# A change to a kernel

A Trainium2 kernel in raw Bass. Each change is traced through the code before it is run; then its result is given, and at the end why.

## The inputs

From the reference program:

~~~python
D_MODEL = 1024
BATCH = 1
SEQ = 512
DEPTH = 2
MEM_LEN = 256
GRID_W = 64
CHUNK = 128
Q_BLOCK = 128
EPS = 1e-6
GM_GROUPS = 4
GM_GROUP_DIM = 128
GM_WIDTH = GM_GROUPS * GM_GROUP_DIM
HEAD_DIM = 64
N_Q_HEADS = 8
N_KV_HEADS = 2
Q_PER_KV = N_Q_HEADS // N_KV_HEADS
ATT_WIDTH = N_Q_HEADS * HEAD_DIM
KV_WIDTH = N_KV_HEADS * HEAD_DIM
ROPE_THETA = 10000.0
MIX_WIDTH = GM_WIDTH + ATT_WIDTH
IN_WIDTH = 2 * GM_WIDTH + ATT_WIDTH + 2 * KV_WIDTH
SPLITS = (GM_WIDTH, 2 * GM_WIDTH, 2 * GM_WIDTH + ATT_WIDTH, 2 * GM_WIDTH + ATT_WIDTH + KV_WIDTH)
X_HEADS = 4
X_HEAD_DIM = D_MODEL // X_HEADS
N_EXPERTS = 16
EC_FACTOR = 2
EXPERT_FF = 1024
PLE_DIM = 256
N_EVEN = (DEPTH + 1) // 2
N_ODD = DEPTH // 2
RWKV_HEADS = 8
RWKV_HEAD_DIM = 64
RWKV_WIDTH = RWKV_HEADS * RWKV_HEAD_DIM
DECAY_RANK = 64
ICLR_RANK = 64
GATE_RANK = 128
RWKV_SHIFT_COLS = 3 * RWKV_WIDTH + DECAY_RANK + ICLR_RANK
RWKV_COLS = RWKV_SHIFT_COLS + GATE_RANK
RWKV_GN_EPS = 64e-5
HYENA_COLS = 3 * HYENA_WIDTH
def setup_inputs(seed=0):
    out = dict(first_inputs(seed))
    for name, value in second_inputs(seed + 1).items():
        if name != "x":
            out[name + "_2"] = value
    return out
def setup_inputs(seed=0):
    import zlib
    import numpy as np
    out = dict(_drawn_inputs(seed))
    spreads = {}
    factors = {'xattn_norm_g': 4.101,
     'mem_norm_g': 3.825,
     'rwkv_w_up_2': 2.758,
     'rwkv_a0_2': 6.008,
     'rwkv_ln_w_2': 8.0,
     'rwkv_ln_b_2': 8.0,
     'hy_f_freq_2': 2.73,
     'na_norm_2': 8.0,
     'na_q_g_2': 8.0,
     'na_k_g_2': 8.0,
     'na_rpb_2': 8.0,
     'ffn_norm_2': 4.071,
     'ffn_conv_b_2': 4.104,
     'ple_norm_2': 150.154}
    for name, (base, spread) in spreads.items():
        noise = np.random.default_rng([zlib.crc32(name.encode()), seed]).standard_normal(out[name].shape)
        drawn = base * np.exp(spread * noise) if base else spread * noise
        out[name] = jnp.asarray(drawn.astype(out[name].dtype))
    for name, factor in factors.items():
        out[name] = (out[name] * factor).astype(out[name].dtype)
    return out
~~~

## The kernel

This version passes the check below. Parts that the changes do not touch are left out, as marked.

~~~python
import math
from dataclasses import dataclass
from contextlib import ExitStack, contextmanager
import numpy as np
import concourse.bass as bass
from concourse import mybir
F32 = mybir.dt.float32
F32R = mybir.dt.float32r
U32 = mybir.dt.uint32
ALU = mybir.AluOpType
ACT = mybir.ActivationFunctionType
AX_X = mybir.AxisListType.X
P = 128
# ... lines 14 to 16 left out
TT = T // P
BANK = 512
EPS = 1e-6
GRID_W = 64
MEM = 256
HEAD = 64
HALF = 64
# ... lines 24 to 34 left out
class Ring:
    def __init__(self, nc, ctx, pieces, slots, lent):
        tile = ctx.enter_context(nc.sbuf_tensor("weight_ring", [P, slots, KT * SLOT_COLS], F32))
        self.landed = [ctx.enter_context(nc.semaphore(f"weights_landed{i}")) for i in range(slots + lent)]
        self.used = ctx.enter_context(nc.semaphore("weights_used"))
        self.begun = ctx.enter_context(nc.semaphore("first_weights_landed"))
        self.second_landed = [ctx.enter_context(nc.semaphore(f"second_half_landed{i}")) for i in range(slots + lent)]
# ... lines 42 to 60 left out
        src, n, _ = self.pieces[0]
        to, src = (a.rearrange("p (k n) -> p k n", n=n)[:, :, cols] for a in (self.tiles[0][:, 0:src.shape[1]], src))
# ... lines 63 to 107 left out
        src, cols, _ = self.pieces[i]
# ... lines 109 to 114 left out
class Core:
    made = 0
    def sbuf(self, ctx, name, shape, dtype=F32):
        self.made += 1
        return ctx.enter_context(self.nc.sbuf_tensor(f"{name}_{self.made}", shape, dtype))
@contextmanager
def stage(nc, *sems):
    with ExitStack() as ctx:
        out = [ctx.enter_context(nc.semaphore(s)) for s in sems]
        with nc.Block(no_gpsimd_drain=True) as block:
            yield block, out
        for s in out:
            nc.sync.sem_clear(s)
def linker(eng, sem):
    count = [0]
    def link(ins):
        count[0] += 1
        ins.then_inc(sem, 1)
        eng.wait_ge(sem, count[0])
        return ins
    return link
def piece_shapes(rows, cols, tall=KT * P, wide=SLOT_COLS):
    return [(r, min(tall, rows - r), c, min(wide, cols - c)) for c in range(0, cols, wide) for r in range(0, rows, tall)]
def col_pieces(flat, rows, cols, tall=KT * P, wide=SLOT_COLS):
# ... lines 139 to 149 left out
class Job:
    def __init__(self, src, rows, outs_of, evac, engine, n_tok=T, gain=None, norm=None, made_by=None, wait_made=None,
# ... lines 152 to 154 left out
        self.src, self.rows, self.outs_of, self.evac, self.engine = src, rows, outs_of, evac, engine
        self.n_tok, self.gain, self.norm, self.made_by, self.wait_made = n_tok, gain, norm, made_by, wait_made
        self.lag, self.after, self.tall, self.made_at = lag, after or {}, tall, made_at
# ... lines 158 to 160 left out
    def __init__(self, src, tiles, inv_n, n_tok=T, by_token=False, gain=None, square_at=0, spread_at=0, root_at=None,
                 made_by=None, wait_made=None, keep=None, weight=None, eps=0):
        self.keep, self.weight, self.eps = keep, weight, eps
        self.src, self.tiles, self.inv_n, self.n_tok, self.by_token = src, list(tiles), inv_n, n_tok, by_token
# ... lines 165 to 173 left out
class Chain:
# ... lines 175 to 178 left out
    def __init__(self, K, ctx, jobs, norms, sems, slots=9, banks=8):
        self.K, self.ring, self.jobs, self.norms, self.slots, self.banks = K, K.ring, jobs, norms, slots, banks
# ... lines 181 to 226 left out
        block, holder = 0, [-1] * self.BLOCKS
# ... lines 228 to 371 left out
        link = linker(act, self.alink)
# ... lines 373 to 419 left out
    def vector(self, dve):
        link = linker(dve, self.dlink)
# ... lines 422 to 448 left out
        def root(norm):
            row, col = self.roots(norm)
            dve.wait_ge(self.rooted, norm.n + 1)
            dve.reciprocal(row, row).then_inc(self.inverse, 1)
# ... lines 453 to 475 left out
        link = linker(pool, self.plink)
# ... lines 477 to 569 left out
def chain(K, make, *names, first=None, then=None, slots=9, banks=8):
    nc = K.nc
    with ExitStack() as ctx:
        block, sems = ctx.enter_context(stage(nc, *Chain.SEMS, *names))
# ... lines 574 to 602 left out
        ins = pe.matmul(to[:, 2 * t:2 * t + 2], src[:, t * P:(t + 1) * P], K.ones_head[:, 0:P:HALF], start=True, stop=True)
    return ins
def head_norms(K, parts, fold=False, load=None):
# ... lines 606 to 610 left out
    with ExitStack() as ctx:
        sq = K.sbuf(ctx, "squares", [P, 2 * QUAD, T])
        rows = K.sbuf(ctx, "root_rows", [P, 2, T])
        inv = K.sbuf(ctx, "inverse_roots", [P, quads, TT, QUAD, 2])
        block, (squared, summed, rooted, turned, inverse, spread, scaled) = ctx.enter_context(stage(
            nc, "squared", "squares_summed", "roots_ready", "roots_turned", "inverse_roots_ready", "roots_spread", "scaled"))
# ... lines 617 to 623 left out
        def _(act):
# ... lines 625 to 629 left out
            def root(g):
                folded = fold and items[g * QUAD][2] == 0
                act.wait_ge(summed, g + 1)
                if g >= 2:
                    act.wait_ge(turned, g - 1)
                act.activation(rows[:, g % 2, :], K.psum[:, SUMS + g % 2, :], ACT.Sqrt,
                               bias=K.eps[:, 4:5] if folded else K.eps[:, 0:1],
                               scale=1.0 if folded else 1.0 / HEAD).then_inc(rooted, 1)
# ... lines 638 to 643 left out
        def _(pe):
# ... lines 645 to 653 left out
            def turn(g):
# ... lines 655 to 659 left out
                ins.then_inc(turned, 1)
# ... lines 661 to 674 left out
        def _(dve):
            for g in range(quads):
                dve.wait_ge(turned, g + 1)
                cols = K.psum[:, TURN + g % 2, :].rearrange("p (t i j) -> p t i j", t=TT, i=QUAD)
                dve.reciprocal(inv[:, g], cols[:, :, :, 0:LANES:LANES // 2]).then_inc(inverse, 1)
# ... lines 680 to 684 left out
def attention(K, heads, n_keys, q_of, k_of, v_of, out_of, scale, window=False):
# ... lines 686 to 690 left out
    with ExitStack() as ctx:
        prob = K.sbuf(ctx, "probs", [P, 3, n_keys])
        probT = K.sbuf(ctx, "probs_t", [P, 2, n_s, T])
        scored = K.sbuf(ctx, "biased_scores", [P, 3, n_keys]) if window else None
        st = K.sbuf(ctx, "softmax_stats", [P, 3, 4])
# ... lines 696 to 705 left out
        def _(sp):
            K.ring.feed(sp, 0)
            if window:
# ... lines 709 to 711 left out
                for h in range(nh):
                    if h >= 2:
                        sp.wait_ge(exp_done, TT * (h - 1))
# ... lines 715 to 719 left out
        def _(pe):
            def score(i):
                h, qt = divmod(i, TT)
                if i >= 3:
                    pe.wait_ge(exp_done, i - 2)
                for k in range(n_k):
                    ins = pe.matmul(ps_s(i), q_of(h, k, qt), k_of(h, k), start=k == 0, stop=k == n_k - 1)
                ins.then_inc(scores, 1)
            def turn(i):
                pe.wait_ge(prob_ready, i + 1)
                if i >= 2:
                    pe.wait_ge(turned_kept, i - 1)
                for s in range(n_s):
                    ins = pe.transpose(ps_t(i)[:, s * P:(s + 1) * P], prob[:, i % 3, s * P:(s + 1) * P], K.ident)
                ins.then_inc(turned, 1)
            def out(h):
                pe.wait_ge(turned_kept, TT * (h + 1))
                for d in range(n_d):
                    p0, o = base(h), n_d * h + d
                    if o >= 3:
                        pe.wait_ge(out_kept, o - 2)
# ... lines 741 to 743 left out
                    ins.then_inc(out_ready, 1)
# ... lines 745 to 753 left out
        def keep(dve, h):
            for d in range(n_d):
                dve.wait_ge(out_ready, n_d * h + d + 1)
# ... lines 757 to 760 left out
                dve.tensor_copy(out_of(h, d), src).then_inc(out_kept, 1)
        @block.vector
        def _(dve):
            link = linker(dve, dlink)
            def row_max(i):
                b = i % 3
                dve.wait_ge(scores, i + 1)
                src = ps_s(i)
                if window:
                    h, qt = divmod(i, TT)
# ... lines 771 to 776 left out
                dve.tensor_scalar(st[:, b, 1:2], st[:, b, 0:1], -scale, None, ALU.mult).then_inc(nmax_ready, 1)
            row_max(0)
            for i in range(n):
# ... lines 780 to 782 left out
                dve.wait_ge(exp_done, i + 1)
                link(dve.reciprocal(st[:, b, 3:4], st[:, b, 2:3]))
                dve.tensor_scalar(prob[:, b, :], prob[:, b, :], st[:, b, 3:4], None, ALU.mult)\
                    .then_inc(prob_ready, 1)
# ... lines 787 to 790 left out
        def _(act):
            def copy(i):
                act.wait_ge(turned, i + 1)
                h, qt = divmod(i, TT)
                if h >= 2 and qt == 0:
                    act.wait_ge(out_ready, n_d * (h - 1))
                act.copy(probT[:, h % 2, :, qt * P:(qt + 1) * P], ps_t(i).rearrange("p (s q) -> p s q", q=P))\
                    .then_inc(turned_kept, 1)
            def exponential(i):
                b = i % 3
                act.wait_ge(nmax_ready, i + 1)
                if i >= 3:
                    act.wait_ge(turned, i - 2)
                src = scored[:, b, :] if window else ps_s(i)
                act.activation(prob[:, b, :], src, ACT.Exp, bias=st[:, b, 1:2], scale=scale,
                               accum_out=st[:, b, 2:3]).then_inc(exp_done, 1)
# ... lines 807 to 822 left out
def paired_attention(K, pairs, q_of, k_of, v_of, out_of, roots):
    nc = K.nc
    n = pairs * TT
    with ExitStack() as ctx:
        prob = K.sbuf(ctx, "probs", [P, 3, 2, T])
        probT = K.sbuf(ctx, "probs_t", [P, 2, 2, TT, T])
        st = K.sbuf(ctx, "softmax_stats", [P, 3, 8])
        (block, (scores, dlink, nmax_ready, exp_done, prob_ready, turned, turned_kept, out_ready, out_kept)) = \
            ctx.enter_context(stage(nc, "scores_ready", "dve_link", "neg_max_ready", "exp_done", "probs_ready",
                                    "probs_turned", "turned_kept", "output_ready", "output_kept"))
        MAX, NMAX, SUM, INV = (slice(2 * i, 2 * i + 2) for i in range(4))
# ... lines 834 to 838 left out
        def _(pe):
            def score(j):
                p, qt = divmod(j, TT)
                if j >= 2:
                    pe.wait_ge(exp_done, 2 * (j - 1))
                for a in range(2):
                    ins = pe.matmul(K.psum[:, 2 * (j % 2) + a, :], q_of(p, a, qt), k_of(p, a), start=True, stop=True)
                ins.then_inc(scores, 1)
            def turn(j):
                if j:
                    pe.wait_ge(turned_kept, j)
                for a in range(2):
                    pe.wait_ge(prob_ready, 2 * j + a + 1)
                    for s in range(TT):
                        ins = pe.transpose(K.psum[:, 4 + a, s * P:(s + 1) * P], prob[:, j % 3, a, s * P:(s + 1) * P], K.ident)
                ins.then_inc(turned, 1)
            def out(j):
                p, qt = divmod(j, TT)
                mine = slice(qt * P, (qt + 1) * P)
                pe.wait_ge(turned_kept, j + 1)
                if p >= 2 and qt == 0:
                    pe.wait_ge(out_kept, p - 1)
# ... lines 861 to 864 left out
                if qt == TT - 1:
                    ins.then_inc(out_ready, 1)
# ... lines 867 to 876 left out
        def _(dve):
            link = linker(dve, dlink)
            def row_max(j):
                b = j % 3
                dve.wait_ge(scores, j + 1)
                link(dve.reduce_max(st[:, b, MAX], score_banks(j), AX_X))
                p, qt = divmod(j, TT)
                dve.tensor_tensor(st[:, b, NMAX], st[:, b, MAX], roots[:, 1, p, qt, :], ALU.mult).then_inc(nmax_ready, 1)
            def keep(p):
                dve.wait_ge(out_ready, p + 1)
                src = K.psum[:, 6 + p % 2, :]
                dve.tensor_copy(out_of(p), src).then_inc(out_kept, 1)
            row_max(0)
            row_max(1)
            for j in range(n):
                b = j % 3
                dve.wait_ge(exp_done, 2 * (j + 1))
                link(dve.reciprocal(st[:, b, INV], st[:, b, SUM]))
                for a in range(2):
                    dve.tensor_scalar(prob[:, b, a, :], prob[:, b, a, :], st[:, b, 6 + a:7 + a], None, ALU.mult)\
                        .then_inc(prob_ready, 1)
# ... lines 898 to 903 left out
        def _(act):
            def exponential(j):
                b = j % 3
                act.wait_ge(nmax_ready, j + 1)
                if j >= 3:
                    act.wait_ge(turned, j - 2)
                for a in range(2):
                    src = K.psum[:, 2 * (j % 2) + a, :]
                    act.activation(prob[:, b, a, :], src, ACT.Exp, bias=st[:, b, 2 + a:3 + a],
                                   scale=roots[:, 0, j // TT, j % TT, a:a + 1],
                                   accum_out=st[:, b, 4 + a:5 + a]).then_inc(exp_done, 1)
            def copy(j):
                p, qt = divmod(j, TT)
                act.wait_ge(turned, j + 1)
                if p >= 2 and qt == 0:
                    act.wait_ge(out_ready, p - 1)
# ... lines 920 to 922 left out
                ins.then_inc(turned_kept, 1)
# ... lines 924 to 939 left out
def gate_and_heads(K, l, u, v, values, vv, qk, q_root, gate_gain, q_gain, k_gain, scale):
    nc = K.nc
    with ExitStack() as ctx:
# ... lines 943 to 947 left out
        st = K.sbuf(ctx, "gate_stats", [P, 3, TT])
# ... lines 949 to 965 left out
        def _(act):
# ... lines 967 to 969 left out
            act.activation(st[:, 1, :], st[:, 0, :], ACT.Sqrt, bias=K.eps[:, 0:1], scale=1.0 / 512).then_inc(v_root, 1)
# ... lines 971 to 974 left out
            act.activation(roots[:, :, :, :].rearrange("p i t h -> p (i t h)"), K.psum[:, SUMS, 0:10 * TT], ACT.Sqrt,
                           bias=K.eps[:, 0:1], scale=1.0 / HEAD).then_inc(root, 1)
            act.wait_ge(turned, 1)
            link(act.copy(vv[:, :, :], K.psum[:, MIX + 3, :].rearrange("p (t f) -> p t f", f=P)))
        @block.tensor
        def _(pe):
            for t in range(TT):
                ins = pe.transpose(K.psum[:, MIX + 3, t * P:(t + 1) * P], values[:, t * P:(t + 1) * P], K.ident)
            ins.then_inc(turned, 1)
# ... lines 984 to 1011 left out
        def _(dve):
# ... lines 1013 to 1019 left out
            for t in range(TT):
                dve.tensor_scalar(v[:, t, :], v[:, t, :], st[:, 2, t:t + 1], None, ALU.mult).then_inc(v_normed, 1)
# ... lines 1022 to 1039 left out
            dve.reciprocal(roots[:, :, :, :], roots[:, :, :, :]).then_inc(inverse, 1)
# ... lines 1041 to 1053 left out
def first_half(K, l):
    nc = K.nc
    c = lambda name, n: K.cols(name, l, n)
    with ExitStack() as ctx:
        both = K.sbuf(ctx, "branches", [P, KT, T])
        u, att, o = both[:, 0:4, :], both[:, 4:8, :], both
        with ExitStack() as inner:
# ... lines 1061 to 1089 left out
            rows = lambda h_: slice(HALF * (h_ % 2), HALF * (h_ % 2) + HALF)
# ... lines 1091 to 1130 left out
class Experts:
    GATE, UP, TURN, ROWS, MISC = 0, 1, 2, 3, 4
    GROUP = 4
    def __init__(self, K, ctx, l, both):
        nc = K.nc
        self.K, self.l, self.both, self.ring = K, l, both, K.ring
        NE = N_EXPERTS
# ... lines 1138 to 1142 left out
    def turned(self, k):
# ... lines 1144 to 1156 left out
        K = self.K
# ... lines 1158 to 1190 left out
    def run(self):
        K, nc, ring = self.K, self.K.nc, self.K.ring
        NE, GROUP = N_EXPERTS, self.GROUP
        W = GROUP * CAP
        psum = K.psum
        with ExitStack() as ctx:
# ... lines 1197 to 1201 left out
            st = K.sbuf(ctx, "router_stats", [P, 6, TT])
            rows = K.sbuf(ctx, "affinities_t", [NE, T])
# ... lines 1204 to 1219 left out
            (block, (squared, summed, rooted, logits_done, logits_kept, logits_turned, x_turned, hi_kept, lo_kept, nmax,
                     exps, affs, affs_turned, places_made, places_turned, gathers, dlink, misc_ready, misc_free,
                     gate_kept, hid_ready, hid_turned, hid_t_kept, y_hi_kept, y_kept, ones_made, landed, columns_made, selector_made, last_ready)) = ctx.enter_context(stage(
                nc, "last_squared", "squares_summed", "roots_ready", "logits_done", "logits_kept", "logits_turned",
                "last_turned", "last_hi_kept", "last_lo_kept", "neg_max_ready", "exps_done", "affinities_ready",
                "affinities_turned", "places_made", "places_turned", "gathers_made", "dve_link", "misc_ready",
                "misc_free", "gate_kept", "hidden_ready", "hidden_turned", "hidden_t_kept", "rows_hi_kept", "rows_kept", "ones_made", "tables_landed", "final_columns_made", "selector_made", "last_tiles_ready"))
# ... lines 1227 to 1237 left out
            def _(pool):
                pool.memset(ones_row[:, :], 1.0).then_inc(ones_made, 1)
                pool.tensor_copy(selector[:, :], K.ident[0:NE, 0:NE]).then_inc(selector_made, 1)
# ... lines 1241 to 1244 left out
            def _(pe):
# ... lines 1246 to 1252 left out
                def pick(c, k):
# ... lines 1254 to 1256 left out
                    for t in range(TT):
                        for m, part in enumerate((self.hi, self.lo)):
# ... lines 1259 to 1271 left out
                def spread_places(e):
                    b = bank()
                    pe.matmul(psum[:, b, :], selector[:, e:e + 1].to_broadcast([NE, P]), place[:, :], start=True, stop=True)\
# ... lines 1275 to 1287 left out
                def turn_hidden(e):
                    pe.wait_ge(hid_ready, e + 1)
                    for j in range(4):
                        ins = pe.transpose(psum[:, self.TURN, j * P:(j + 1) * P], hid[:, j * P:(j + 1) * P], K.ident)
# ... lines 1292 to 1308 left out
                def put_back(e, d):
# ... lines 1310 to 1313 left out
                    for m, part in enumerate((y_hi, y_lo)):
# ... lines 1315 to 1320 left out
                def carry(n):
                    d, half, b = kept_here[n]
                    pe.matmul(psum[:, b, :], K.ident, K.x[:, 4 * half + d, :], start=True, stop=False)
                def last_put_back(d, half, b):
                    mine = slice(HALF * half, HALF * half + HALF)
                    for m, part in enumerate((y_hi, y_lo)):
# ... lines 1327 to 1332 left out
                for t in range(TT):
                    for m, of in enumerate((self.total, square)):
# ... lines 1335 to 1338 left out
                for t in range(TT):
                    ins = pe.transpose(psum[:, 3, t * NE:(t + 1) * NE], rows[:, t * P:(t + 1) * P], K.ident[0:NE, 0:NE])
                ins.then_inc(logits_turned, 1)
                pe.wait_ge(affs, 1)
                for t in range(TT):
                    ins = pe.transpose(psum[0:NE, 2, t * P:(t + 1) * P], aff[:, t, :], K.ident)
                ins.then_inc(affs_turned, 1)
                pe.wait_ge(places_made, 1)
                for t in range(TT):
                    ins = pe.transpose(psum[:, 1, t * NE:(t + 1) * NE], place[:, t * P:(t + 1) * P].bitcast(F32), K.ident[0:NE, 0:NE])
# ... lines 1349 to 1365 left out
                for e in range(NE):
                    c, j = divmod(e, GROUP)
# ... lines 1368 to 1404 left out
            def _(act):
                act.activation(square[:, :], K.x[:, KT - 1, :], ACT.Square).then_inc(squared, 1)
                act.wait_ge(summed, 1)
                act.activation(st[:, 0, :], psum[:, 4, 0:TT], ACT.Sqrt, bias=K.eps[:, 0:1], scale=1.0 / D).then_inc(rooted, 1)
# ... lines 1409 to 1413 left out
                for t in range(TT):
                    act.activation(aff[:, t, :], psum[:, 3, t * NE:(t + 1) * NE], ACT.Exp, bias=st[:, 3, t:t + 1],
                                   scale=st[:, 1, t:t + 1], accum_out=st[:, 4, t:t + 1]).then_inc(exps, 1)
                for e in range(NE):
                    c, j = divmod(e, GROUP)
# ... lines 1419 to 1426 left out
                for n, (d, half, b) in enumerate(kept_here):
# ... lines 1428 to 1430 left out
            def _(dve):
                link = linker(dve, dlink)
# ... lines 1433 to 1447 left out
                def gather_of(c):
                    at = place_t[:, :, c * GROUP:(c + 1) * GROUP].rearrange("p t (e o) -> p t e o", o=1)
                    ids = places[:, 1:].rearrange("p (o s) -> p o s", o=1)
                    for t in range(TT):
                        dve.tensor_tensor(gather[:, t, :].rearrange("p (e s) -> p e s", s=CAP),
                                          at[:, t].to_broadcast([P, GROUP, CAP]), ids.to_broadcast([P, GROUP, CAP]),
# ... lines 1454 to 1463 left out
                dve.tensor_copy(rows[:, :], psum[0:NE, 7, :]).then_inc(logits_kept, 1)
                self.split_lo(dve, KT - 2).then_inc(lo_kept, 1)
                dve.wait_ge(rooted, 1)
                link(dve.reciprocal(st[:, 1, :], st[:, 0, :]))
                dve.wait_ge(logits_turned, 1)
                link(dve.reduce_max(st[:, 2, :], psum[:, 3, 0:TT * NE].rearrange("p (t e) -> p t e", e=NE), AX_X))
                dve.scalar_tensor_tensor(out=st[:, 3, :], in0=st[:, 2, :], scalar=-1.0, in1=st[:, 1, :], op0=ALU.mult,
# ... lines 1471 to 1474 left out
                link(dve.reciprocal(st[:, 5, :], st[:, 4, :]))
                per_token = lambda i: st[:, i, :].rearrange("p (t o) -> p t o", o=1).to_broadcast([P, TT, NE])
# ... lines 1477 to 1481 left out
                link(dve.tensor_copy(rows[:, :], psum[0:NE, 2, :]))
                for _ in range(CAP // 8):
                    link(dve.max(best[:, :], rows[:, :]))
                    link(dve.match_replace(rows[:, :], best[:, :], rows[:, :], -1.0))
                link(dve.tensor_scalar(place[:, :], rows[:, :], 0.0, None, ALU.is_lt))
# ... lines 1487 to 1499 left out
                for e in range(NE):
                    c, j = divmod(e, GROUP)
# ... lines 1502 to 1536 left out
def over_chunks(ap):
    return ap.unsqueeze(1).to_broadcast([P, NCH, HALF])
def chunks(ap):
    return ap.rearrange("p (n t) -> p n t", n=NCH)
def rwkv_low_rank(K, z, wa, sg, tmp, rest):
    with stage(K.nc, "mixed_ready", "dve_link", "act_link", "resets_made") as (block, (mixed, dlink, alink, made)):
# ... lines 1543 to 1553 left out
        def _(dve):
            link = linker(dve, dlink)
# ... lines 1556 to 1572 left out
class Early:
    def __init__(self, K, hp, z, wa, lora, rest, x, w, norms, together):
        self.K, self.hp, self.z, self.wa, self.lora, self.x, self.w, self.norms = K, hp, z, wa, lora, x, w, norms
# ... lines 1576 to 1605 left out
    def gate(self, act, d, bank):
        for a, (slot, bias) in enumerate(((XQ, "rwkv_w0_2"), (XA, "rwkv_a0_2"))):
# ... lines 1608 to 1649 left out
def rwkv_early(K, early):
    with stage(K.nc, *Early.PART_1, *Early.PART_2) as (block, sems):
# ... lines 1652 to 1686 left out
def rwkv_operands(K, hp, x, w, eC, bonus, norms):
# ... lines 1688 to 1694 left out
    with stage(nc, "inverse_norms", "norms_spread", "exps_ready", "unit_keys_ready", "decays_taken", "rates_ready",
               "bonus_ready", "values_turned", "dve_link", "pool_link", "act_link") as (block, (
                   inverse, spread, exps, unit, taken, rates, bon, turned, dlink, plink, alink)):
# ... lines 1698 to 1701 left out
        def _(pe):
# ... lines 1703 to 1715 left out
            for ins in last:
                ins.then_inc(turned, 1)
        @block.scalar
        def _(act):
# ... lines 1720 to 1723 left out
            for d in range(2):
                act.wait_ge(turned, 2)
                link(act.copy(w[d][:, VT, :], K.psum[:, 1 + d, :]))
        @block.vector
        def _(dve):
            link = linker(dve, dlink)
            dve.tensor_scalar(norms[:, 0], norms[:, 0], 1e-12, None, ALU.max).then_inc(inverse, 1)
            dve.wait_ge(inverse, 1)
            dve.reciprocal(norms[:, 1], norms[:, 0]).then_inc(inverse, 1)
# ... lines 1733 to 1762 left out
def rwkv_chunk_matrices(K, w):
    nc = K.nc
    ops = [(BTT, BETA, None, None), (AT, BETA, KAPPA, "strict"), (R1, BETA, RHO, "upto"),
           (T_INV, KAPPA, BETA, "turned"), (GT, GAMMA, None, None), (BT, GAMMA, KAPPA, "strict"),
# ... lines 1767 to 1769 left out
    with stage(nc, "products_ready", "kept_dve", "kept_act", "dve_link", "level_masked") as (block, (
            ready, kept, akept, dlink, masked)):
# ... lines 1772 to 1775 left out
        def _(pe):
            for i, (_, a, b, _) in enumerate(ops):
# ... lines 1778 to 1791 left out
        def _(act):
            for i, (slot, _, _, _) in enumerate(ops):
# ... lines 1794 to 1799 left out
        def _(dve):
            link = linker(dve, dlink)
            done = 0
            for i, (slot, _, _, kind) in enumerate(ops):
                for d in range(2):
# ... lines 1805 to 1807 left out
                    mask = {"strict": (M_LT, M_GT), "upto": (M_LE, M_GE), "turned": (M_GT, M_LT)}[kind][d]
                    dve.scalar_tensor_tensor(out=chunks(w[d][:, Y_MAT if kind == "turned" else slot, :]),
# ... lines 1810 to 1813 left out
                    if kind == "turned":
# ... lines 1815 to 1827 left out
def rwkv_inverses(K, w, early):
    with stage(K.nc, "level_masked", "y_ready", "y_kept", "t_updates_ready", "t_updated", "u_updates_ready",
               "u_updated", "u_begun", "dve_link", *Early.PART_1) as (block, (
                   masked, y_ready, y_kept, t_upd, t_updated, u_upd, u_updated, u_begun, dlink, *sems)):
# ... lines 1832 to 1887 left out
        def _(dve):
            link = linker(dve, dlink)
# ... lines 1890 to 1906 left out
def rwkv_states(K, w, eC, y, early):
    nc = K.nc
    with ExitStack() as ctx:
        w1 = K.sbuf(ctx, "state_reads", [P, 2, HALF])
        state = [w[d][:, T_INV, 0:2 * HALF].rearrange("p (s c) -> p s c", s=2) for d in range(2)]
        block, (zeroed, w1_ready, w1_kept, sa_ready, sa_kept, s_ready, s_kept, y_ready, y_link, *sems) = ctx.enter_context(
            stage(nc, "states_zeroed", "w1_ready", "w1_kept", "sa_ready", "sa_kept", "s_ready", "s_kept", "y_ready", "y_link",
# ... lines 1914 to 1931 left out
        def _(pe):
            rows = lambda h: slice(HALF * h, HALF * h + HALF)
            at = lambda d, step: slice(order[d][step] * HALF, (order[d][step] + 1) * HALF)
            def read_values(step):
                def op(d, h):
                    r, s = rows(h), at(d, step)
                    return pe.matmul(K.psum[r, d, 0:HALF], w[d][r, BT, s], w[d][r, VT, s], start=True, stop=False)
                return op
            def read_state(step):
                def op(d, h):
                    r, s = rows(h), at(d, step)
# ... lines 1943 to 1945 left out
            def solve(step):
                def op(d, h):
                    r, s = rows(h), at(d, step)
                    return pe.matmul(K.psum[r, 2 + d, 0:HALF], w[d][r, U_INV, s], w1[r, d, :], start=True, stop=True)
                return op
            def update_known(step):
                def op(d, h):
                    r, s = rows(h), at(d, step)
# ... lines 1954 to 1957 left out
            def update_solved(step):
                def op(d, h):
                    r, s = rows(h), at(d, step)
# ... lines 1961 to 1963 left out
            def output_known(step):
                def op(d, h):
                    r, s = rows(h), at(d, step)
# ... lines 1967 to 1970 left out
            def output_solved(step):
                def op(d, h):
                    r, s = rows(h), at(d, step)
# ... lines 1974 to 2027 left out
def rwkv_finish(K, y, bonus, g_up, sg, tmp, gated):
    inv = 1.0 / HEAD
    with ExitStack() as ctx:
        scale = K.sbuf(ctx, "group_scales", [P, 4, TT, 2])
        block, (means, centred, var, root, inverse, spread, gates, dlink, squared, signal_gated) = ctx.enter_context(stage(
            K.nc, "means_ready", "centred", "variances_ready", "roots_ready", "inverse_roots_ready", "roots_spread",
            "gates_ready", "dve_link", "squared", "signal_gated"))
# ... lines 2035 to 2065 left out
        def _(dve):
            link = linker(dve, dlink)
# ... lines 2068 to 2072 left out
            dve.reciprocal(scale[:, :, :, :], scale[:, :, :, :]).then_inc(inverse, 1)
# ... lines 2074 to 2094 left out
        lora, g_up, K.resets = spare[:, 0:2, :], spare[:, 2, :], spare[:, 3, :]
# ... lines 2096 to 2130 left out
        o, src = self.to(m), self.raw[:, m % 3, :]
        dve.wait_ge(self.centred, m + 1)
        link(dve.scalar_tensor_tensor(out=o[:, 1:T], in0=src[:, 0:T - 1], scalar=self.w[0][:, m:m + 1], in1=o[:, 1:T],
                                      op0=ALU.mult, op1=ALU.add))
# ... lines 2135 to 2143 left out
def filtered_signal(K, x0, v, pack, out):
    nc = K.nc
    with ExitStack() as ctx:
# ... lines 2147 to 2155 left out
        st = K.sbuf(ctx, "signal_by_token", [P, TT, 512])
# ... lines 2157 to 2161 left out
        block, (dft_landed, idft_landed, decay_landed, turned, kept, product, reduced, sines, made, decayed, squared, added,
                added_kept, folded, differed, ready, even_kept, odd_kept, products_made, summed, root, biased, sums_ready,
                dlink) = ctx.enter_context(stage(
# ... lines 2165 to 2167 left out
                    "signal_biased", "result_ready", "dve_link"))
# ... lines 2169 to 2185 left out
        def _(pe):
# ... lines 2187 to 2196 left out
            def transform(i):
                of, f, a = transforms[i]
                src = st if of == SIGNAL else (decay, taps[:, TT:, :])[a]
# ... lines 2200 to 2230 left out
            for t in range(TT):
                odd, j = divmod(t, 2)
                for c in range(4):
                    src = halves_of_tokens(v[:, c, :])[:, odd, j * P:(j + 1) * P]
                    ins = pe.transpose(K.psum[:, t, c * P:(c + 1) * P], src, K.ident)
                ins.then_inc(turned, 1)
# ... lines 2237 to 2263 left out
        def _(act):
# ... lines 2265 to 2273 left out
            for t in range(TT):
                act.wait_ge(turned, t + 1)
                act.copy(st[:, t, :], K.psum[:, t, :]).then_inc(kept, 1)
# ... lines 2277 to 2283 left out
            for c in range(4):
                act.activation(v[:, c, :], v[:, c, :], ACT.Copy, scale=K.cols("hy_bias_2", 0, 4)[:, c:c + 1])\
                    .then_inc(biased, 1)
# ... lines 2287 to 2294 left out
        def _(dve):
            link = linker(dve, dlink)
# ... lines 2297 to 2349 left out
            for m, t in enumerate((0, 2, 1, 3)):
# ... lines 2351 to 2363 left out
            link(dve.reciprocal(scale[:, 1, :], scale[:, 0, :]))
            dve.wait_ge(biased, 4)
# ... lines 2366 to 2374 left out
def ffn_jobs(K, ctx, l, hidden, made_by, centred, convolved, gelu_done, multiplied):
# ... lines 2376 to 2379 left out
    def centre(C, i, act, link):
        g, j = divmod(i, 4)
        C.kept(act, up, i)
        if i >= 6:
            g_old, j_old = divmod(i - 6, 4)
# ... lines 2385 to 2390 left out
    def multiply(C, i, dve, link):
        for m in conv.ripe(i):
            conv.sides(m, dve, link)
            g, j = divmod(m, 4)
# ... lines 2395 to 2406 left out
def embedding_jobs(K, l, p, pp, g, down, gate_done, embedded):
    proj = Job(lambda k: p[:, k, :], 256, [columns_of(D)], lambda i, act, ps, link, r: act.copy(pp[:, i, :], ps),
               lambda i: "act", wait_made=lambda C, eng, k: eng.wait_ge(K.p_landed, 16 * (l + 1)))
    def sigmoid(C, i, act, link):
        C.kept(act, gate, i)
        act.activation(g[:, i, :], g[:, i, :], ACT.Sigmoid).then_inc(gate_done, 1)
    def embed(C, i, dve, link):
        dve.wait_ge(gate_done, i + 1)
        C.kept(dve, proj, i)
        link(dve.tensor_tensor(g[:, i, :], pp[:, i, :], g[:, i, :], ALU.mult))
        dve.tensor_tensor(K.x[:, i, :], K.x[:, i, :], g[:, i, :], ALU.add).then_inc(embedded, 1)
    norm = Norm(stream(K), range(KT), 1.0 / D, made_by=lambda k: (down, k))
    gate = Job(stream(K), D, [feature(), feature()],
               lambda i, dve, ps, link, r: dve.tensor_tensor(g[:, i, :], ps, r[0], ALU.mult), lambda i: "dve",
               gain=K.cols("ple_norm_2", l, KT), norm=norm, made_by=norm.made_by,
               after={"act": sigmoid, "dve": embed})
    return [proj, gate], norm
def by_columns(a):
    return a.rearrange("p (c r) -> p r c", c=GRID_W)
def by_rows(a):
    return a.rearrange("p (r c) -> p c r", c=GRID_W)
def load_bias(K, sp, table, landed, p):
    sp.dma_start(table[:, p % 2], K.dram["na_bias"][p].rearrange("q (c a k) -> q c a k", c=2, a=2)).then_inc(landed[p % 2], 16)
def near_attention(K, q, k, v, table, landed, pairs=8):
    nc = K.nc
    n = pairs * TT
    W = 2 * P
    rows = lambda a: slice(HALF * a, HALF * a + HALF)
    key_tiles = lambda qt: (qt, qt + 1) if qt < TT - 1 else (0, TT - 1)
    with ExitStack() as ctx:
# ... lines 2437 to 2445 stand in the diff
            K.ring.feed(sp, 0)
            for p in range(2, pairs):
                sp.wait_ge(biased, 2 * TT * (p - 1))
                load_bias(K, sp, table, landed, p)
        @block.tensor
        def _(pe):
            def score(j):
                p, qt = divmod(j, TT)
                if j >= 2:
                    pe.wait_ge(biased, 2 * (j - 1))
                for a in range(2):
                    tiles = k[rows(a), p, :].rearrange("p (s t) -> p s t", t=P)
                    keys = tiles[:, qt:qt + 2, :] if qt < TT - 1 else tiles[:, 0:TT:TT - 1, :]
                    ins = pe.matmul(K.psum[:, 2 * (j % 2) + a, 0:W], q[rows(a), p, qt * P:(qt + 1) * P], keys,
                                    start=True, stop=True)
                ins.then_inc(scores, 1)
            def turn(j):
# ... lines 2463 to 2469 stand in the diff
                ins.then_inc(turned, 1)
# ... lines 2471 to 2494 stand in the diff
            def row_max(j):
                b = j % 4
                p, qt = divmod(j, TT)
                dve.wait_ge(scores, j + 1)
                dve.wait_ge(landed[p % 2], 16 * (p // 2 + 1))
                if j >= 4:
                    dve.wait_ge(turned, j - 3)
                for a in range(2):
                    dve.tensor_tensor_reduce(out=prob[:, b, a, :], in0=K.psum[:, 2 * (j % 2) + a, 0:W],
# ... lines 2504 to 2527 stand in the diff
            def exponential(j):
                b = j % 4
                for a in range(2):
                    act.wait_ge(biased, 2 * j + a + 1)
                    act.activation(prob[:, b, a, :], prob[:, b, a, :], ACT.Exp, bias=st[:, b, a:a + 1], scale=-1.0,
                                   accum_out=st[:, b, 2 + a:3 + a]).then_inc(exp_done, 1)
# ... lines 2534 to 2541 stand in the diff
            for j in range(n):
                if j + 1 < n:
                    exponential(j + 1)
                copy(j)
def neighbourhood(K, q, k, v):
    with ExitStack() as ctx:
        table = K.sbuf(ctx, "bias_tables", [P, 2, 2, 2, 2 * P])
        landed = [ctx.enter_context(K.nc.semaphore(f"bias_landed{i}")) for i in range(2)]
        def first_tables(sp):
            for p in range(2):
                load_bias(K, sp, table, landed, p)
        head_norms(K, [([a[:, t, :] for t in range(KT)], K.cols(g, 0, 1)) for a, g in ((q, "na_q_g_2"), (k, "na_k_g_2"))],
                   fold=True, load=first_tables)
        near_attention(K, q, k, v, table, landed)
def second_block(K):
    nc = K.nc
    names = ("centred", "convolved", "gelu_done", "multiplied", "gate_done", "embedded")
    with ExitStack() as ctx:
        arena = K.sbuf(ctx, "second_block_tiles", [P, 24, T])
        u, ya, hidden, pp, g = arena[:, 0:12, :], arena[:, 12:16, :], arena[:, 0:FT, :], arena[:, 0:8, :], arena[:, 8:16, :]
        q, k, v = arena[:, 8:16, :], arena[:, 16:24, :], arena[:, 0:8, :].rearrange("p (t a) b -> p t (a b)", t=TT)
        pack = arena[:, 20:24, :].rearrange("p t n -> p (t n)")
        with ExitStack() as inner:
            z = K.sbuf(inner, "z_rwkv", [P, 14, T])
            with ExitStack() as short:
                def split_in(centred, convolved):
                    conv = Convolution(K, short, [K.cols("hy_short_w_2", i, 12) for i in range(3)],
                                       K.cols("hy_short_b_2", 0, 12), lambda m: u[:, m, :], 12, 14, centred, convolved)
                    def evac(i, dve, ps, link, r):
# ... lines 2571 to 2593 left out
        with ExitStack() as inner:
            p = K.sbuf(inner, "p", [P, 2, T])
            def keep_qkv(i, eng, ps, link, r):
                cut = lambda a: a.rearrange("p (c r) -> p c r", c=GRID_W)
                if i < 2 * KT:
# ... lines 2599 to 2602 left out
                    eng.tensor_tensor(to[:, GRID_W - 8:, :], cut(ps)[:, 0:8, :], root[:, 0:8, :], ALU.mult)
                    return eng.tensor_tensor(to[:, 0:GRID_W - 8, :], cut(ps)[:, 8:, :], root[:, 8:, :], ALU.mult)
                quarter, t = divmod(i - 2 * KT, TT)
                return eng.activation(v[:, t, quarter * 256:quarter * 256 + 256], ps, ACT.Copy, scale=r[1][:, t:t + 1])
            def upto_attention(*sems):
# ... lines 2608 to 2612 left out
                qkv = Job(stream(K), D, [feature()] * 4 + [by_token(TT)] * 2, keep_qkv,
                          lambda i: "dve" if i < 2 * KT else "act", gain=K.cols("na_norm_2", 0, KT), norm=of_na,
                          made_by=of_na.made_by, wait_made=of_na.wait_made,
                          view=(by_columns, lambda a: a.rearrange("p (r c) -> p r c", c=GRID_W)))
# ... lines 2617 to 2650 left out
def build(nc, dram, out):
    K = Core()
    K.nc, K.dram, K.out = nc, dram, out
    layout, n_cols = column_layout()
    with ExitStack() as ctx:
        K.psum = ctx.enter_context(nc.psum_tensor("psum", [P, 8, BANK], F32))
        K.x = ctx.enter_context(nc.sbuf_tensor("x", [P, KT, T], F32))
        const = ctx.enter_context(nc.sbuf_tensor("constants", [P, N_CONST * P], F32))
        cols = ctx.enter_context(nc.sbuf_tensor("columns", [P, n_cols], F32))
        eps = ctx.enter_context(nc.sbuf_tensor("eps", [P, 5], F32))
        final = ctx.enter_context(nc.sbuf_tensor("final_columns", [P, 2, KT], F32))
        K.final_gain, K.final_weight = final[:, 0, :], final[:, 1, :]
        K.ident, K.ones, K.ones_head, K.swap = (const[:, i * P:(i + 1) * P] for i in range(4))
        K.const = const
        K.eps = eps
# ... lines 2666 to 2668 left out
        K.cols = column
        K.network_landed = ctx.enter_context(nc.semaphore("filter_network_landed"))
        K.rwkv_landed = ctx.enter_context(nc.semaphore("rwkv_weights_landed"))
        x_landed = [ctx.enter_context(nc.semaphore(f"x_landed{t}")) for t in range(KT)]
        columns_landed = ctx.enter_context(nc.semaphore("columns_landed"))
        K.constants_landed, K.constants_awaited = ctx.enter_context(nc.semaphore("constants_landed")), False
# ... lines 2675 to 2678 left out
        K.x_here = x_here
# ... lines 2680 to 2688 left out
        K.load_rest = load_rest
        K.p_landed = ctx.enter_context(nc.semaphore("embedding_landed"))
        K.mem_landed = ctx.enter_context(nc.semaphore("memory_landed"))
        K.stored = ctx.enter_context(nc.semaphore("result_stored"))
        first_pieces, second_pieces = weight_pieces(dram)
        K.ring = Ring(nc, ctx, first_pieces + second_pieces, RING, RING_1 + LENT)
        with ExitStack() as first:
            more = first.enter_context(nc.sbuf_tensor("weight_ring_first", [P, RING_1, KT * SLOT_COLS], F32))
            K.ring.lend([more[:, i, :] for i in range(RING_1)], len(first_pieces))
            K.mem = K.sbuf(first, "memory", [P, KT, MEM])
            with stage(nc, "made") as (block, (made,)):
# ... lines 2700 to 2705 left out
                def _(pool):
                    for i, v in enumerate((EPS, GN_EPS, 0.0, 1e-12, HEAD * EPS)):
# ... lines 2708 to 2712 left out
def weight_pieces(dram):
    out = []
    for l in range(2):
# ... lines 2716 to 2720 left out
        for e in range(N_EXPERTS):
            gate, up, down = (col_pieces(dram[w][l, e], D, D, tall=D // 2, wide=D) for w in ("w_gate", "w_up", "w_down"))
            six = [gate[0], up[0], gate[1], up[1]] + down if e == 0 else gate + up + down
            out += [(src, n, ExpertPiece(6 < 6 * e + i < 14 or 6 * e + i > 6 * N_EXPERTS - 3)) for i, (src, n, _) in enumerate(six)]
# ... lines 2725 to 2737 left out
def constants():
# ... lines 2739 to 2748 left out
    for n, s in enumerate(small):
        c[:, C64 + n * HALF:C64 + (n + 1) * HALF] = s
    return c
def rope_tables():
    rows = T // GRID_W
    row = np.repeat(np.arange(rows, dtype=np.float32), GRID_W)
    col = np.tile(np.arange(GRID_W, dtype=np.float32), rows)
    n = HEAD // 4
    f = np.exp(np.float32(-math.log(10000.0)) * np.arange(n, dtype=np.float32) / np.float32(n)).astype(np.float32)
    ang = np.concatenate([row[:, None] * f, col[:, None] * f], axis=-1)
    d = np.arange(P) % HEAD
# ... lines 2760 to 2777 left out
def layouts(a):
    layout, n_cols = column_layout()
    heads = np.concatenate([np.r_[t * HEAD:(t + 1) * HEAD, (t + 4) * HEAD:(t + 5) * HEAD] for t in range(4)])
# ... lines 2781 to 2808 left out
def near_bias(rpb):
    def table(q_cols, k_cols):
        c, r = (x.ravel()[:, None] for x in np.meshgrid(q_cols, np.arange(8), indexing="ij"))
        kc, kr = (x.ravel()[None, :] for x in np.meshgrid(k_cols, np.arange(8), indexing="ij"))
        first = np.clip(c - 8, 0, GRID_W - 16)
# ... lines 2814 to 2816 left out
    edges = table(np.r_[GRID_W - 8:GRID_W, 0:8], np.r_[0:16, GRID_W - 16:GRID_W])
# ... lines 2818 to 2875 left out
~~~

## The check

Each version is built for the chip and then run in the instruction-level simulator with its race detector on. The run must end, and the outputs must be finite and agree with the reference within bounds. A version can fail by a data race, a semaphore race, a deadlock, NaN or inf, wrong values, a read of memory that it has not written, or a refusal by the build. The simulator fills memory that was never written with NaN and refuses most reads of bytes that still belong to an earlier tile.

## Change 1, to the kernel above

~~~diff
--- before.py
+++ after.py
@@ -2437,9 +2437,10 @@
         prob = K.sbuf(ctx, "probs", [P, 4, 2, W])
         probT = K.sbuf(ctx, "probs_t", [P, 2, TT, 2, 2, P])
         st = K.sbuf(ctx, "softmax_stats", [P, 4, 6])
-        block, (scores, dlink, biased, exp_done, prob_ready, turned, turned_kept, out_ready, out_kept) = ctx.enter_context(
-            stage(nc, "scores_ready", "dve_link", "scores_biased", "exp_done", "probs_ready", "probs_turned", "turned_kept",
-                  "output_ready", "output_kept"))
+        rows_out = K.sbuf(ctx, "output_rows", [P, 2, P])
+        block, (scores, dlink, biased, exp_done, turned, turned_kept, out_ready, rows_kept, out_turned, out_kept) = \
+            ctx.enter_context(stage(nc, "scores_ready", "dve_link", "scores_biased", "exp_done", "probs_turned", "turned_kept",
+                                    "output_ready", "output_rows_kept", "output_turned", "output_kept"))
         SUM, INV = (slice(2 * i, 2 * i + 2) for i in (1, 2))
         @block.sync
         def _(sp):
@@ -2463,7 +2464,7 @@
                 if j >= 2:
                     pe.wait_ge(turned_kept, j - 1)
                 for a in range(2):
-                    pe.wait_ge(prob_ready, 2 * j + a + 1)
+                    pe.wait_ge(exp_done, 2 * j + a + 1)
                     for s in range(2):
                         at = (2 * a + s) * P
                         ins = pe.transpose(K.psum[:, 4 + j % 2, at:at + P], prob[:, j % 4, a, s * P:(s + 1) * P], K.ident)
@@ -2471,24 +2472,32 @@
             def out(j):
                 p, qt = divmod(j, TT)
                 pe.wait_ge(turned_kept, j + 1)
-                if p >= 2 and qt == 0:
-                    pe.wait_ge(out_kept, p - 1)
-                for s, tile in enumerate(key_tiles(qt)):
-                    for a in range(2):
-                        ins = pe.matmul(K.psum[rows(a), 6 + p % 2, qt * P:(qt + 1) * P],
-                                        v[:, tile, (2 * p + a) * HEAD:(2 * p + a + 1) * HEAD],
-                                        probT[:, p % 2, qt, a, s, :], start=s == 0, stop=s == 1)
-                if qt == TT - 1:
-                    ins.then_inc(out_ready, 1)
+                if j:
+                    pe.wait_ge(rows_kept, j)
+                for a in range(2):
+                    for s, tile in enumerate(key_tiles(qt)):
+                        ins = pe.matmul(K.psum[:, 6, rows(a)], probT[:, p % 2, qt, a, s, :],
+                                        v[:, tile, (2 * p + a) * HEAD:(2 * p + a + 1) * HEAD], start=s == 0, stop=s == 1)
+                ins.then_inc(out_ready, 1)
+            def turn_out(j):
+                p, qt = divmod(j, TT)
+                pe.wait_ge(rows_kept, j + 1)
+                if p and qt == 0:
+                    pe.wait_ge(out_kept, p)
+                pe.transpose(K.psum[:, 7, qt * P:(qt + 1) * P], rows_out[:, j % 2, :], K.ident).then_inc(out_turned, 1)
             score(0)
             score(1)
             for j in range(n):
                 if j + 2 < n:
                     score(j + 2)
                 turn(j)
+                if j >= 2:
+                    turn_out(j - 2)
                 if j:
                     out(j - 1)
+            turn_out(n - 2)
             out(n - 1)
+            turn_out(n - 1)
         @block.vector
         def _(dve):
             link = linker(dve, dlink)
@@ -2504,24 +2513,31 @@
                                              in1=table[:, p % 2, qt // (TT - 1), a, :], scale=-1.0, scalar=3.0e38,
                                              op0=ALU.add, op1=ALU.min, accum_out=st[:, b, a:a + 1]).then_inc(biased, 1)
             def keep(p):
-                dve.wait_ge(out_ready, p + 1)
-                src = K.psum[:, 6 + p % 2, :].rearrange("p (c r) -> p c r", c=GRID_W)
+                dve.wait_ge(out_turned, TT * (p + 1))
+                src = K.psum[:, 7, :].rearrange("p (c r) -> p c r", c=GRID_W)
                 to = by_rows(q[:, p, :])
                 dve.tensor_copy(to[:, 8:, :], src[:, 0:GRID_W - 8, :])
                 dve.tensor_copy(to[:, 0:8, :], src[:, GRID_W - 8:, :]).then_inc(out_kept, 1)
+            def scale_rows(j):
+                b = j % 4
+                dve.wait_ge(exp_done, 2 * (j + 1))
+                link(dve.reciprocal(st[:, b, INV], st[:, b, SUM]))
+                dve.wait_ge(out_ready, j + 1)
+                if j >= 2:
+                    dve.wait_ge(out_turned, j - 1)
+                dve.tensor_tensor(rows_out[:, j % 2, :].rearrange("p (a d) -> p a d", a=2),
+                                  K.psum[:, 6, 0:P].rearrange("p (a d) -> p a d", a=2),
+                                  st[:, b, INV].unsqueeze(2).to_broadcast([P, 2, HEAD]), ALU.mult).then_inc(rows_kept, 1)
             row_max(0)
             row_max(1)
             for j in range(n):
-                b = j % 4
-                dve.wait_ge(exp_done, 2 * (j + 1))
-                link(dve.reciprocal(st[:, b, INV], st[:, b, SUM]))
-                for a in range(2):
-                    dve.tensor_scalar(prob[:, b, a, :], prob[:, b, a, :], st[:, b, 4 + a:5 + a], None, ALU.mult)\
-                        .then_inc(prob_ready, 1)
                 if j + 2 < n:
                     row_max(j + 2)
                 if j % TT == 2 and j // TT >= 1:
                     keep(j // TT - 1)
+                if j:
+                    scale_rows(j - 1)
+            scale_rows(n - 1)
             keep(pairs - 1)
         @block.scalar
         def _(act):
@@ -2534,8 +2550,8 @@
             def copy(j):
                 p, qt = divmod(j, TT)
                 act.wait_ge(turned, j + 1)
-                if p >= 2 and qt == 0:
-                    act.wait_ge(out_ready, p - 1)
+                if j >= 2 * TT:
+                    act.wait_ge(out_ready, j - 2 * TT + 1)
                 act.copy(probT[:, p % 2, qt].rearrange("p a s q -> p (a s q)"), K.psum[:, 4 + j % 2, :])\
                     .then_inc(turned_kept, 1)
             exponential(0)
~~~

### Trace

**1. The diff, hunk by hunk.**
- Hunk 1: adds SBUF `rows_out` [P, 2, P]. Drops semaphore `prob_ready`, and adds `rows_kept` and `out_turned`.
- Hunk 2: `turn` (PE, banks 4 and 5) waits on `exp_done` where it waited on `prob_ready`.
- Hunk 3: `out(j)` swaps its operands and writes bank 6, columns `rows(a)`, every trip. New `turn_out(j)` transposes `rows_out[:, j % 2]` into bank 7. PE order and tail change.
- Hunk 4: `keep` reads bank 7 after `out_turned`. New `scale_rows(j)` takes the reciprocal and multiplies bank 6 into `rows_out`. The scaling of `prob` is removed, and the DVE order changes.
- Hunk 5: `copy(j)` waits `out_ready` at `j - 2*TT + 1` from j = 8.

**2. Names and constants.** TT is 512/128 = 4, and n is 32. The left side unpacks ten names: scores, dlink, biased, exp_done, turned, turned_kept, out_ready, rows_kept, out_turned, out_kept. The string list has ten entries in the same meaning order. Does anything still use `prob_ready`? Its wait in `turn` and its increment in the DVE loop both go, and no printed line of the function keeps it.

**3. Shapes of `out`.** The stationary operand `probT[:, p % 2, qt, a, s, :]` is [128 keys, 128 queries]. The moving `v[:, tile, ...]` is [128 keys, 64]. The matmul gives lhsT.T @ rhs, so [128 queries, 64] lands in bank 6, columns 0:64 for a = 0 and 64:128 for a = 1. Could the second group's `start` harm the first? The Trainium skill's PSUM page says that `first_mm` clears bits over the bank, not data. Loop order is now a outside, s inside, so group a = 0 has received both tiles before a = 1 starts. Nothing later accumulates onto columns 0:64.

**4. Shapes of `turn_out`, and meaning.** `rows_out[:, j % 2, :]` is [query, 64a+d]. Its transpose is [64a+d, query] at bank 7, columns qt*128 onward. The old code put partition `rows(a)` and column qt*128+q in the same places, so `keep` reads the layout that it read before. The factor 1/sum is per query and head. It is applied as `st[:, b, INV]` of shape [P, 2], unsqueezed to [P, 2, 1] and broadcast over 64, against the (a d) view. That is the same product, moved past a linear sum. Exponentials have the row maximum subtracted, so the unscaled sums stay small.

**5. Operand legality of the new multiply.** in0 is PSUM bank 6, in1 is SBUF and out is SBUF fp32. There is one PSUM input, which the PSUM page allows. The transpose is fp32 from SBUF into PSUM with a 128x128 identity, the form that `turn` uses. Every operand starts at partition 0.

**6. The `prob` slots without the DVE write.** `turn(j)` waits `exp_done` 2j+a+1. ACT increments once per a, in order, so for j = 0 the values are 1 and 2, and for j = 31 they are 63 and 64. `row_max(j)` rewrites slot j%4 after `turned` >= j-3, so for j = 4 `turn(0)` is finished. That transpose itself followed `exponential(0)`, so the bias columns of `st` are free too.

**7. Is the SUM column overwritten before the later reciprocal reads it?** The reciprocal of trip j moved from DVE trip j to trip j+1. `exponential(j+4)` writes `st[:, b, 2+a]` only after `biased` 2(j+4)+a+1, which comes from `row_max(j+4)`, run in DVE trip j+2. `scale_rows(j)` runs in trip j+1, and its reciprocal goes through `link`, which waits for completion. For j = 0: reciprocal(0) in trip 1, `row_max(4)` in trip 2, `exponential(4)` after it. Ordered.

**8. INV column.** The write then read within one trip is fenced by `link`. Reuse four trips later: `scale_rows(j+3)` waited `out_ready` j+4, and `out(j+3)` waited `rows_kept` j+3, which includes the multiply of trip j. The old read therefore completed.

**9. `rows_out` slots.** `scale_rows(j)` from j = 2 waits `out_turned` >= j-1, which counts `turn_out(0..j-2)`. For j = 2 the value 1 means that `turn_out(0)` has read slot 0; for j = 31 the value 30 covers `turn_out(29)`. The reader waits `rows_kept` j+1. Both directions are fenced, and each read follows a full 128-column write.

**10. Bank 6.** Can PE write while DVE reads? `out(j)` waits `rows_kept` >= j, so the multiply of j-1 has completed. The multiply of j waits `out_ready` j+1, incremented by the last of four matmuls. The tensor page says matmuls complete in program order, so the other three are finished. There is only one bank-6 buffer, and these two waits make the two engines strictly alternate.

**11. Bank 7.** `turn_out(4)` waits `out_kept` 1; `turn_out(28)` waits 7. `keep(p)` waits `out_turned` 4(p+1), and the next writer needs `out_kept` p+1. Only the second copy of `keep` increments. The first copy is earlier on the same engine, whose queue is strict FIFO; does the increment cover its read? The DRAIN described by the vector page keeps the next op from starting until the pipe empties, so the first copy's bank reads are over. `keep(p)` overwrites `q[:, p]` after all four outputs of pair p, well after its scores.

**12. `probT` reuse.** `copy(8)` writes slot p%2 = 0, qt = 0, last read by `out(0)`; it waits `out_ready` 1. `copy(31)` waits 24, which is `out(0..23)`. It replaces the pair-level wait with the exact trip.

**13. Deadlock, first trips.** PE trip 0: score(2) needs `biased` 2, then turn(0). PE trip 1: score(3), turn(1), out(0) needing `copy(0)`. DVE trip 0: row_max(2). DVE trip 1: row_max(3), then scale_rows(0) needing out(0). PE trip 2: score(4) needs row_max(2), then turn(2), turn_out(0) needing scale_rows(0), and out(1) needing `rows_kept` 1. DVE trip 2: row_max(4) needs score(4) and turn(0), then scale_rows(1). No wait looks forward.

**14. Deadlock, a middle trip with `keep`.** DVE trip 6: row_max(8) needs score(8) and `turned` 5. keep(0) needs `out_turned` 4, and turn_out(3) is in PE trip 5. scale_rows(5) then needs out(5), from PE trip 6. PE trip 6: score(8) needs row_max(6), turn(6), turn_out(4) needs keep(0), then out(5). keep(0) precedes scale_rows(5) and does not depend on turn_out(4), so the chain advances. ACT runs exponential(7), needing row_max(7) of DVE trip 5, before copy(6).

**15. Deadlock, tail.** DVE trip 30: keep(6) needs `out_turned` 28, and turn_out(27) is in PE trip 29. PE after the loop: turn_out(30) needs scale_rows(30), in DVE trip 31. out(31) needs `turned_kept` 32 and `rows_kept` 31. scale_rows(31) needs `out_ready` 32. turn_out(31) needs `rows_kept` 32. keep(7) needs `out_turned` 32, and turn_out has run 32 times. All drain.

**16. Semaphores and space.** Each new semaphore is incremented by one engine, in order, and cleared after the block. `rows_out` adds 1 KiB per partition; the ring's sizes are left out, so a total cannot be formed.

**17. Weighing.** No fault emerged. The riskiest new access is the single-buffered bank 6, closed by `pe.wait_ge(rows_kept, j)` and `dve.wait_ge(out_ready, j + 1)`. The SUM column read one trip later comes next, closed by `row_max(j+4)` following the linked reciprocal. The residual risk is unseen space. The forecast is that the version passes.

Verdict before the run: it passes the check (chance of passing: 90 in 100).

### Result

The version passed the check. It also gave the right result on a Trainium2 chip.

## Why change 1 passed

A near version deadlocked:

~~~text
DeadlockException: Deadlock detected!
simulate(): machine quiescent with 12 timeline(s) still parked — deadlock:
  Core 0: PE waits for DVE, DVE waits for PE.
  Core 0: PE is stuck at I-26994 (Matmult, kernel.py:2487): output_kept (Sem158) is 0 and must be >= 1. DVE I-27540 (TensorCopy, kernel.py:2520) would add 1, but comes 3 instructions after I-27536, where DVE is stuck; 7 more instructions would add to it.
  Core 0: DVE is stuck at I-27536 (EventSemaphore, just before kernel.py:2528): output_ready (Sem211) is 5 and must be >= 6. PE I-27000 (Matmult, kernel.py:2479) would add 1, but comes 5 instructions after I-26994, where PE is stuck; 26 more instructions would add to it.
[cut]
~~~

From that version to this one:

~~~diff
--- before.py
+++ after.py
@@ -2534,8 +2534,8 @@
                 if j + 2 < n:
                     row_max(j + 2)
+                if j % TT == 2 and j // TT >= 1:
+                    keep(j // TT - 1)
                 if j:
                     scale_rows(j - 1)
-                if j % TT == 2 and j // TT >= 1:
-                    keep(j // TT - 1)
             scale_rows(n - 1)
             keep(pairs - 1)
~~~

The easiest place to break was the order inside the DVE loop. Bank 7 is a single buffer: `turn_out(4)` must wait for `keep(0)` through `pe.wait_ge(out_kept, p)`, and on PE it stands before `out(5)` in trip 6. On DVE, `scale_rows(5)` waits for `out(5)` through `dve.wait_ge(out_ready, j + 1)`. So `keep(0)` must come before `scale_rows(5)`, and the printed loop puts `keep(j // TT - 1)` first. `keep(0)` needs only `out_turned` 4, met by `turn_out(3)` in PE trip 5, which rests on `scale_rows(3)` in DVE trip 4.

The near version swaps the two calls, and the message shows the cycle: PE is stuck with `output_kept` at 0 and needing 1, while DVE is stuck with `output_ready` at 5 and needing 6. The copy that would add to `output_kept` stands behind DVE's wait, and the matmul that would add to `output_ready` stands behind PE's. The rule comes from the code and the message: each engine runs its own stream in order, so a wait must not stand ahead of the instruction that its partner needs before it can meet that wait.

Bank 6 alternates by `rows_kept` and `out_ready`. The delayed read of SUM precedes `row_max(j + 4)`, which gates the next `exponential` on that slot.

The trace in hindsight. Step 14 decided it: `keep(0)` precedes `scale_rows(5)` and needs only `out_turned` 4, which is exactly what the near version breaks. Step 11 is false where it says DRAIN "keeps the next op from starting until the pipe empties": the vector page says that a next op that is not held starts earlier, and the two copies in `keep` have matching start quadrants, so the second is not held. Its order rests on the strict FIFO queue, not on DRAIN. Step 17 named bank 6 as the riskiest access, though the keep order was the tighter point. Step 16 left space open because lines are left out; the build settles it.

To carry over. When a change adds a single-buffered PSUM hand-over between two engines, run both loops by hand at the trip where the buffer is reused, and check that the releasing call stands before any wait for work queued behind that reuse.
